# A change to a kernel

A Trainium2 kernel in Tile. Each change is traced through the code before it is run; then its result is given, and at the end why.

## The reference

~~~python
import jax, jax.numpy as jnp
from jax import lax
import numpy as np
D_MODEL = 1024
BATCH = 1
SEQ = 1024
DEPTH = 1
CHUNK = 64
POOL_GROUPS = 4
POOL_WINDOWS = (2, 4, 8, 16)
POOL_WIDTH = D_MODEL // 2
POOL_GROUP_DIM = POOL_WIDTH // POOL_GROUPS
SB_HEAD_DIM = 64
SB_HEADS = D_MODEL // 128
SB_WIDTH = SB_HEADS * SB_HEAD_DIM
SB_BLOCK = 128
MEM_LEN = 256
X_HEADS = 4
X_HEAD_DIM = D_MODEL // 16
X_WIDTH = X_HEADS * X_HEAD_DIM
N_BRANCHES = 3
D_FF = -(-8 * D_MODEL // (3 * 256)) * 256
RMS_EPS = 1e-6
IN_WIDTH = POOL_WIDTH + 3 * SB_WIDTH + X_WIDTH + N_BRANCHES * D_MODEL
kernel_name = "hybrid_pool_stickbreak_memx_block"
def rmsnorm(x, g):
    xf = x.astype(jnp.float32)
    y = xf * lax.rsqrt(jnp.mean(xf * xf, axis=-1, keepdims=True) + RMS_EPS) * g.astype(jnp.float32)
    return y.astype(x.dtype)
def pool_mixer(p, w_mix, scale):
    b, s, _ = p.shape
    pg = p.astype(jnp.float32).reshape(b, s, POOL_GROUPS, POOL_GROUP_DIM)
    c = jnp.concatenate([jnp.zeros((b, 1, POOL_GROUPS, POOL_GROUP_DIM), jnp.float32),
                         jnp.cumsum(pg, axis=1)], axis=1)
    windows = jnp.array(POOL_WINDOWS, jnp.int32)
    t1 = jnp.arange(1, s + 1, dtype=jnp.int32)[:, None]
    lo = jnp.maximum(t1 - windows[None, :], 0)
    g_idx = jnp.arange(POOL_GROUPS, dtype=jnp.int32)[None, :]
    c_lo = c[:, lo, g_idx]
    count = jnp.minimum(t1, windows[None, :]).astype(jnp.float32)
    mixed = (c[:, 1:] - c_lo) / count[None, :, :, None] - pg
    mixed = mixed.astype(p.dtype)
    y = jnp.einsum('bsgc,gcd->bsgd', mixed, w_mix)
    return y.reshape(b, s, POOL_WIDTH) * scale
def stick_breaking_attention(q, k, v):
    b, s, h, dh = q.shape
    nb = s // SB_BLOCK
    scale = 1.0 / float(np.sqrt(dh))
    kf = k.astype(jnp.float32).transpose(0, 2, 1, 3)
    vf = v.astype(jnp.float32).transpose(0, 2, 1, 3)
    qb = q.astype(jnp.float32).transpose(0, 2, 1, 3).reshape(b, h, nb, SB_BLOCK, dh)
    qb = qb.transpose(2, 0, 1, 3, 4)
    key_pos = jnp.arange(s, dtype=jnp.int32)[None, :]
    def one_block(args):
        q_blk, bi = args
        z = jnp.einsum('bhqd,bhkd->bhqk', q_blk, kf) * scale
        qpos = bi * SB_BLOCK + jnp.arange(SB_BLOCK, dtype=jnp.int32)[:, None]
        mask = key_pos < qpos
        log1m = jnp.where(mask, jax.nn.log_sigmoid(-z), 0.0)
        excl = lax.cumsum(log1m, axis=3, reverse=True) - log1m
        a = jnp.where(mask, jnp.exp(jax.nn.log_sigmoid(z) + excl), 0.0)
        return jnp.einsum('bhqk,bhkd->bhqd', a, vf)
    out = lax.map(one_block, (qb, jnp.arange(nb, dtype=jnp.int32)))
    out = out.transpose(1, 0, 3, 2, 4).reshape(b, s, h * dh)
    return out.astype(q.dtype)
def memory_cross_attention(q, mem_n, w_mem_kv):
    b, s = q.shape[:2]
    m = mem_n.shape[1]
    kv = (mem_n @ w_mem_kv).reshape(b, m, 2, X_HEADS, X_HEAD_DIM)
    mk, mv = kv[:, :, 0], kv[:, :, 1]
    scores = jnp.einsum('bshd,bmhd->bhsm', q.astype(jnp.float32), mk.astype(jnp.float32))
    p = jax.nn.softmax(scores / float(np.sqrt(X_HEAD_DIM)), axis=-1)
    out = jnp.einsum('bhsm,bmhd->bshd', p, mv.astype(jnp.float32))
    return out.reshape(b, s, X_WIDTH).astype(q.dtype)
def setup_inputs(seed: int = 0) -> dict:
    key = jax.random.key(seed)
    ks = jax.random.split(key, 20)
    f32 = jnp.float32
    def nrm(k, shape, fan_in):
        return jax.random.normal(k, shape, f32) * (fan_in ** -0.5)
    def gain(k, shape):
        return 1.0 + 0.02 * jax.random.normal(k, shape, f32)
    L = DEPTH
    return {
        "x": jax.random.normal(ks[0], (BATCH, SEQ, D_MODEL), f32),
        "mem": jax.random.normal(ks[1], (BATCH, MEM_LEN, D_MODEL), f32),
        "norm_mix_pre": gain(ks[2], (L, D_MODEL)),
        "w_in": nrm(ks[3], (L, D_MODEL, IN_WIDTH), D_MODEL),
        "w_pool_mix": nrm(ks[4], (L, POOL_GROUPS, POOL_GROUP_DIM, POOL_GROUP_DIM), POOL_GROUP_DIM),
        "pool_scale": gain(ks[5], (L, POOL_WIDTH)),
        "w_pool_o": nrm(ks[6], (L, POOL_WIDTH, D_MODEL), POOL_WIDTH),
        "w_sb_o": nrm(ks[7], (L, SB_WIDTH, D_MODEL), SB_WIDTH),
        "norm_mem": gain(ks[8], (L, D_MODEL)),
        "w_mem_kv": nrm(ks[9], (L, D_MODEL, 2 * X_WIDTH), D_MODEL),
        "w_x_o": nrm(ks[10], (L, X_WIDTH, D_MODEL), X_WIDTH),
        "w_out": nrm(ks[11], (L, D_MODEL, D_MODEL), D_MODEL),
        "norm_mix_post": gain(ks[12], (L, D_MODEL)),
        "norm_ffn_pre": gain(ks[13], (L, D_MODEL)),
        "w_ffn_in": nrm(ks[14], (L, D_MODEL, 2 * D_FF), D_MODEL),
        "w_ffn_out": nrm(ks[15], (L, D_FF, D_MODEL), D_FF),
        "norm_ffn_post": gain(ks[16], (L, D_MODEL)),
    }
def reference(x, mem, norm_mix_pre, w_in, w_pool_mix, pool_scale, w_pool_o, w_sb_o,
              norm_mem, w_mem_kv, w_x_o, w_out, norm_mix_post, norm_ffn_pre,
              w_ffn_in, w_ffn_out, norm_ffn_post):
    b, s, d = x.shape
    h = x
    for l in range(DEPTH):
        n = rmsnorm(h, norm_mix_pre[l])
        proj = n @ w_in[l]
        o0 = POOL_WIDTH
        o1 = o0 + 3 * SB_WIDTH
        o2 = o1 + X_WIDTH
        p_in = proj[..., :o0]
        qkv = proj[..., o0:o1].reshape(b, s, 3, SB_HEADS, SB_HEAD_DIM)
        xq = proj[..., o1:o2].reshape(b, s, X_HEADS, X_HEAD_DIM)
        gates = jax.nn.sigmoid(proj[..., o2:].astype(jnp.float32)).reshape(b, s, N_BRANCHES, d)
        y_pool = pool_mixer(p_in, w_pool_mix[l], pool_scale[l]) @ w_pool_o[l]
        y_sb = stick_breaking_attention(qkv[:, :, 0], qkv[:, :, 1], qkv[:, :, 2]) @ w_sb_o[l]
        mem_n = rmsnorm(mem, norm_mem[l])
        y_x = memory_cross_attention(xq, mem_n, w_mem_kv[l]) @ w_x_o[l]
        merged = (gates[:, :, 0] * y_pool.astype(jnp.float32)
                  + gates[:, :, 1] * y_sb.astype(jnp.float32)
                  + gates[:, :, 2] * y_x.astype(jnp.float32)).astype(h.dtype)
        h = h + rmsnorm(merged @ w_out[l], norm_mix_post[l])
        n2 = rmsnorm(h, norm_ffn_pre[l])
        gu = n2 @ w_ffn_in[l]
        ff = (jax.nn.silu(gu[..., :D_FF]) * gu[..., D_FF:]) @ w_ffn_out[l]
        h = h + rmsnorm(ff, norm_ffn_post[l])
    return h
_drawn_inputs = setup_inputs
def setup_inputs(seed=0):
    import zlib
    import numpy as np
    out = dict(_drawn_inputs(seed))
    spreads = {}
    factors = {'norm_mix_pre': 2.971,
     'pool_scale': 11.564,
     'norm_mem': 8.0,
     'norm_mix_post': 3.515,
     'norm_ffn_pre': 3.311,
     'norm_ffn_post': 17.547}
    for name, (base, spread) in spreads.items():
        noise = np.random.default_rng([zlib.crc32(name.encode()), seed]).standard_normal(out[name].shape)
        drawn = base * np.exp(spread * noise) if base else spread * noise
        out[name] = __import__('jax').numpy.asarray(drawn.astype(out[name].dtype))
    for name, factor in factors.items():
        out[name] = (out[name] * factor).astype(out[name].dtype)
    return out
~~~

## The kernel

This version passes the check below. Parts that the changes do not touch are left out, as marked.

~~~python
from contextlib import ExitStack
import concourse.bass as bass
import concourse.tile as tile
from concourse import mybir
from concourse.masks import make_identity
from concourse._compat import with_exitstack
F32 = mybir.dt.float32
F32R = mybir.dt.float32r
AF = mybir.ActivationFunctionType
ALU = mybir.AluOpType
PSUM = bass.MemoryType.PSUM
P = 128
D = 1024
KT = D // P
S = 1024
C = 512
NC = S // C
MEM = 256
NH = 8
HD = 64
XH = 4
DFF = 2816
NFF = DFF // P
EPS = 1e-6
SCALE = 0.125
LEAD = 8
HOLD = 3
EARLY = 3
PAIRED = 6
FILL_FIRST = 4
FILL_LAST = 8
TB = C // P
G_PRE, G_MEM, G_FPRE, G_POOL = 0, 8, 16, 24
@with_exitstack
def hybrid_block(
    ctx: ExitStack,
    tc: tile.TileContext,
    x: bass.AP,
    x_rows: bass.AP,
    mem: bass.AP,
    gains: bass.AP,
    post: bass.AP,
    w_pool: bass.AP,
    w_pool_l: bass.AP,
    w_q: bass.AP,
    w_k: bass.AP,
    w_v: bass.AP,
    w_xq: bass.AP,
    w_gate: bass.AP,
    w_mix: bass.AP,
    w_pool_o: bass.AP,
    w_sb_o: bass.AP,
    w_mk: bass.AP,
    w_mv: bass.AP,
    w_x_o: bass.AP,
    w_out: bass.AP,
    w_ffn_in: bass.AP,
    w_ffn_out: bass.AP,
    out: bass.AP,
):
    nc = tc.nc
    const = ctx.enter_context(tc.tile_pool(name="const", bufs=1))
    act = ctx.enter_context(tc.tile_pool(name="act", bufs=32))
    wpool = ctx.enter_context(tc.tile_pool(name="w", bufs=6))
    ap_ = ctx.enter_context(tc.tile_pool(name="a", bufs=16))
    b1p = ctx.enter_context(tc.tile_pool(name="b1", bufs=8))
    b2p = ctx.enter_context(tc.tile_pool(name="b2", bufs=8))
    cp = ctx.enter_context(tc.tile_pool(name="c", bufs=12))
    dp = ctx.enter_context(tc.tile_pool(name="d", bufs=6))
    rp = ctx.enter_context(tc.tile_pool(name="r", bufs=4))
    small = ctx.enter_context(tc.tile_pool(name="small", bufs=3))
    dram = ctx.enter_context(tc.tile_pool(name="dram", bufs=1, space=bass.MemoryType.DRAM))
    pa = ctx.enter_context(tc.tile_pool(name="pa", bufs=3, space=PSUM))
    pz = ctx.enter_context(tc.tile_pool(name="pz", bufs=2, space=PSUM))
    pt = ctx.enter_context(tc.tile_pool(name="pt", bufs=2, space=PSUM))
    pv = ctx.enter_context(tc.tile_pool(name="pv", bufs=1, space=PSUM))
    def t_act():
        return act.tile([P, C], F32R, tag="act", name="act")
    def t_a(dt=F32):
        return ap_.tile([P, C], dt, tag="a", name="a")
    def t_b1(dt=F32):
        return b1p.tile([P, C], dt, tag="b1", name="b1")
    def t_b2(dt=F32):
        return b2p.tile([P, C], dt, tag="b2", name="b2")
    def t_c(dt=F32):
        return cp.tile([P, C + 16], dt, tag="c", name="c")
    def t_d(dt=F32):
        return dp.tile([P, C + 16], dt, tag="d", name="d")
    def t_g():
        return small.tile([P, C], F32, tag="g", name="g", bufs=2)
    def t_r(dt=F32):
        return rp.tile([P, C + 16], dt, tag="r", name="r")
    def load(dst, src, queue=nc.sync):
        if dst.dtype == F32R and queue is not nc.gpsimd:
            dst, src = dst.bitcast(F32), src.bitcast(F32)
        tc.keep_in_program_order(queue.dma_start(dst, src))
    def ps_a():
        return pa.tile([P, C], F32, tag="pa", name="pa")
    def ps_z():
        return pz.tile([P, C], F32, tag="pz", name="pz")
    def ps_t():
        return pt.tile([P, C], F32, tag="pt", name="pt")
    def ps_v():
        return pv.tile([P, C], F32, tag="pv", name="pv")
    g_sb = const.tile([P, 28], F32, name="g_sb")
    nc.gpsimd.dma_start(g_sb, gains)
    ident = const.tile([P, P], F32, name="ident")
    make_identity(nc, ident)
    ones = const.tile([P, P], F32, name="ones")
    nc.vector.memset(ones, 1.0)
    mhalf = const.tile([P, 4], F32, name="mhalf")
    nc.vector.memset(mhalf, -0.5)
    zero = const.tile([P, 1], F32, name="zero")
    nc.vector.memset(zero, 0.0)
    warm = const.tile([P, 1], F32, name="warm")
# ... lines 116 to 119 left out
    rcnt = const.tile([P, 16], F32, name="rcnt")
    for k in range(16):
        nc.gpsimd.memset(rcnt[:, k : k + 1], 1.0 / (16 - k))
    def gain(base, k):
        return g_sb[:, base + k : base + k + 1]
    def split(src, n=C, lo=nc.vector, into=None):
        ws = wpool.tile([P, C], F32, tag="ws", name="ws", bufs=3)
        load(ws[:, :n], src)
        if into is None:
            wh = wpool.tile([P, C], F32R, tag="wh", name="wh", bufs=5)
            wl = wpool.tile([P, C], F32R, tag="wl", name="wl", bufs=5)
        else:
            wh, wl = into(), into()
        with tc.high_priority():
            nc.scalar.copy(wh[:, :n], ws[:, :n])
            lo.tensor_sub(wl[:, :n], ws[:, :n], wh[:, :n].bitcast(F32))
        return wh, wl
    def mm3(ps, lh, ll, rh, rl, first, last, onto=False):
        nc.tensor.matmul(ps, lh, rh, start=first, stop=False, skip_group_check=onto)
        nc.tensor.matmul(ps, lh, rl, start=False, stop=False, skip_group_check=onto)
        nc.tensor.matmul(ps, ll, rh, start=False, stop=last, skip_group_check=onto)
    def split_ps(hi, lo, ps):
        nc.scalar.copy(hi, ps)
        nc.vector.tensor_sub(lo, ps, hi.bitcast(F32))
    def inv_root(v, n):
        r = small.tile([P, 4], F32, tag="rc", name="rc")
        nc.gpsimd.tensor_tensor(r[:, :n], v[:, :n], mhalf[:, :n], ALU.pow)
        return r
    def rms_rows(ssum, width, pc, dst):
# ... lines 149 to 153 left out
        v = small.tile([P, 4], F32, tag="rv", name="rv")
        nc.vector.tensor_scalar(v[:, :nb], pc[:, :nb], 1.0 / D, EPS, ALU.mult, ALU.add)
        r = inv_root(v, nb)
        diag = t_r()
        for b in range(nb):
            nc.vector.tensor_scalar(
# ... lines 160 to 166 left out
    xgl = [[None] * NC for _ in range(KT)]
    ssum = [t_r()[:, :C] for _ in range(NC)]
    pp = [[ps_a(), ps_a()], [ps_a(), ps_z()], [ps_z(), ps_v()], [None, None]]
    w_units = [None] * KT
    def pool_step(k):
        wh, wl = w_units[k]
        for g in range(3):
            for c in range(NC):
                gs = slice(g * P, (g + 1) * P)
                mm3(pp[g][c], wh[:, gs], wl[:, gs], xgh[k][c], xgl[k][c], k == 0, k == KT - 1)
    xs = []
    for k in range(KT):
        for c in range(NC):
            if c == 0:
                xr = act.tile([P, C], F32, tag="act", name="act")
                xs.append(xr)
            else:
                xr = t_d()[:, :C]
            load(xr, x[k, c])
            if c == 0:
                w_units[k] = split(w_pool[k], 3 * P)
            nc.scalar.activation(xgh[k][c], xr, AF.Copy, scale=gain(G_PRE, k))
            xgl[k][c] = (t_b1 if k < 4 else t_b2)(F32R)
            nc.vector.scalar_tensor_tensor(
                xgl[k][c], xr, gain(G_PRE, k), xgh[k][c].bitcast(F32), ALU.mult, ALU.subtract
# ... lines 192 to 200 left out
    HK = KT // 2
    A = {n: [None] * HK for n in ("11", "12", "21", "22", "S1", "S2", "S3", "S4")}
    def parts(src, hi, lo, eng=nc.vector):
        nc.scalar.copy(hi, src)
        eng.tensor_sub(lo, src, hi.bitcast(F32))
        return hi, lo
    def normed_x(k, c, t, kept=False):
        if not kept:
            load(t, x[k, c])
        nc.vector.scalar_tensor_tensor(t, t, gain(G_PRE, k), rbc[c], ALU.mult, ALU.mult)
        return t
# ... lines 212 to 216 left out
    for q in range(4):
        h, l = t_act(), t_act()
        for i in range(2):
            k, s = 2 * q + i, slice(i * MEM, (i + 1) * MEM)
# ... lines 221 to 230 left out
    for c in range(NC):
        rb = t_r()[:, :C]
        rms_rows(ssum[c], C, pc[:, c * TB : (c + 1) * TB], rb)
        rbc.append(rb)
        pool_step(4 + c)
        if c == 1:
            first_mk = [split(w_mk[0, half]) for half in range(2)]
            first_gate = [t_g(), t_g()]
            for half in range(2):
                load(first_gate[half], w_gate[KT, half])
        else:
            for q in range(HK):
                A["11"][q] = parts(normed_x(q, 0, xs[q], True), t_act(), t_act())
    for q in range(4):
        sq = t_c()[:, :C]
# ... lines 246 to 253 left out
    for q in range(HK):
        A["12"][q] = parts(normed_x(q + HK, 0, xs[q + HK], True), t_act(), t_act())
    raw_d = [
        [dram.tile([P, C], F32, name=f"raw{g}{c}") for c in range(NC)] for g in range(4)
    ]
    pp[3] = [ps_a(), ps_a()]
    def keep_raw(g, c):
        t = t_c()[:, :C]
        nc.scalar.copy(t, pp[g][c])
        nc.gpsimd.dma_start(raw_d[g][c], t)
# ... lines 264 to 273 left out
    def project(src, m, cs=range(NC), lo=nc.vector, ps=ps_a):
        accs = {c: ps() for c in cs}
        for half in range(2):
            wh, wl = split(src[m, half], lo=lo)
            for c in cs:
                for q in range(4):
                    k, qs = half * 4 + q, slice(q * P, (q + 1) * P)
                    ah, al = A[("1", "2")[c] + ("1", "2")[half]][q]
                    mm3(accs[c], wh[:, qs], wl[:, qs], ah, al, k == 0, k == KT - 1)
        return accs
    def stack_k(ps, n, hi, lo):
        nc.scalar.copy(hi[0][:HD, :n], ps[:HD, :n])
        nc.scalar.copy(hi[1][HD:, :n], ps[HD:, :n])
        nc.vector.tensor_sub(lo[0][:HD, :n], ps[:HD, :n], hi[0][:HD, :n].bitcast(F32))
        nc.vector.tensor_sub(lo[1][HD:, :n], ps[HD:, :n], hi[1][HD:, :n].bitcast(F32))
        for t in (hi, lo):
            nc.gpsimd.dma_start(t[0][HD:, :n], t[0][:HD, :n])
            nc.gpsimd.dma_start(t[1][:HD, :n], t[1][HD:, :n])
    def split_v(ps, n_heads, dst, scale=None):
        v = dst.rearrange("p (a b d) -> p a b d", b=4, d=HD)[:, : n_heads // 2]
        pv_ = ps[:, : n_heads * HD].rearrange("p (a b d) -> p a b d", b=2, d=HD)
        if scale is None:
            nc.scalar.copy(v[:, :, 0:4:3, :], pv_)
            nc.vector.tensor_sub(v[:, :, 1:3, :], pv_, v[:, :, 0:4:3, :].bitcast(F32))
# ... lines 298 to 304 left out
    def add_halves(ps, n, e, dst):
        own, other = (slice(0, HD), slice(HD, P)) if e == 0 else (slice(HD, P), slice(0, HD))
        t = small.tile([P, MEM], F32, tag="t", name="t", bufs=2)
        nc.scalar.copy(t[own, :n], ps[other, :n])
        nc.vector.tensor_add(dst[own], ps[own, :n], t[own, :n])
    mkh = [t_c(F32R)[:, :C] for _ in range(2)]
    mkl = [t_c(F32R)[:, :C] for _ in range(2)]
    for p in range(2):
# ... lines 313 to 320 left out
        mk = small.tile([P, MEM], F32, tag="t", name="t", bufs=2)
        nc.vector.tensor_mul(mk, pk[:, :MEM], rmb[:, :MEM])
        stack_k(mk, MEM, hi, lo)
    mv = [t_c(F32R)[:, :C] for _ in range(2)]
    pmv = [ps_a(), ps_a()]
    for q in range(4):
        wh, wl = split(w_mv[q])
        for i in range(2):
            k, s = 2 * q + i, slice(i * MEM, (i + 1) * MEM)
            for b in range(2):
                bs = slice(b * P, (b + 1) * P)
                mm3(
                    pmv[b][:, :MEM], mnh[k][:, bs], mnl[k][:, bs], wh[:, s], wl[:, s],
                    k == 0, k == KT - 1,
                )
    for b in range(2):
        split_v(pmv[b], XH, mv[b], rm[:, b : b + 1])
    def w_parts(u, lo=nc.vector):
        wh = wpool.tile([P, C], F32R, tag="wh", name="wh", bufs=5)
        wl = wpool.tile([P, C], F32R, tag="wl", name="wl", bufs=5)
        return parts(u, wh, wl, lo)
    def product(ps, w, a, first=False):
        wh, wl = w
        for q in range(HK):
            qs = slice(q * P, (q + 1) * P)
            ah, al = A[a][q]
            mm3(ps, wh[:, qs], wl[:, qs], ah, al, first and q == 0, q == HK - 1, not first)
    def copied(ps):
        t = t_c()[:, :C]
        nc.scalar.copy(t, ps)
        return t
    def aside():
        if background:
            background.pop(0)()
    background = []
    def quarters(src, m):
        raw = [[None, None], [None, None]]
        for h, i in ((0, 0), (1, 0), (0, 1), (1, 1)):
            raw[h][i] = t_b2()
            load(raw[h][i], src[m + i, h])
        return raw
    def opening(raw, sink, other=ps_a):
        (b11, b12), (b21, b22) = raw
        X, Y = ps_a(), other()
        product(X, w_parts(b11), "11", True)
        p1 = copied(X)
        product(Y, w_parts(b21), "12", True)
        nc.vector.tensor_add(p1, Y, p1)
        sink(0, 0, p1)
        return X
    def pairs(jobs, raws=None):
        raws = raws or [jobs[0][0]()]
        ahead = len(raws)
        opened = [opening(raws[j], jobs[j][1], (ps_a, ps_z)[j]) for j in range(ahead)]
        for j, (_, sink) in enumerate(jobs):
            (b11, b12), (b21, b22) = raws[j]
            if len(raws) == j + 1 < len(jobs):
                raws.append(jobs[j + 1][0]())
            X, Y = opened[j], ps_a()
            t = b11
            nc.vector.tensor_sub(t, b12, t)
            product(Y, w_parts(t), "S1", True)
            s5 = copied(Y)
            aside()
            nc.vector.tensor_sub(t, b22, t)
            product(X, w_parts(t), "S2")
            s2 = copied(X)
            product(Y, w_parts(b22), "S4")
            nc.vector.tensor_add(s2, Y, s2)
            sink(0, 1, s2)
            aside()
            nc.vector.tensor_sub(b12, b22, b12)
            product(X, w_parts(b12), "S3")
            nc.vector.tensor_add(s5, X, s5)
            sink(1, 1, s5)
            nc.vector.tensor_sub(b21, b21, t)
            if len(opened) == j + 1 < len(jobs):
                opened.append(opening(raws[j + 1], jobs[j + 1][1]))
            product(X, w_parts(b21), "22")
            sink(1, 0, X)
            aside()
    gated = [
        [[dram.tile([P, C], F32, name=f"gt{b}{m}{c}") for c in range(NC)] for m in range(KT)]
        for b in range(3)
    ]
    def to_gate(b, m):
        def sink(c, i, t):
            u = t_g() if c == 1 and i == 0 else t
            nc.scalar.activation(u, t, AF.Sigmoid)
            nc.gpsimd.dma_start(gated[b][m + i][c], u)
        return sink
    gate_accs = {}
    def gate_step(t, half, c, w):
        wh, wl = w
        if half == 0:
            gate_accs[t, c] = ps_a()
        for q in range(HK):
            qs = slice(q * P, (q + 1) * P)
            ah, al = A[("1", "2")[c] + ("1", "2")[half]][q]
            mm3(
                gate_accs[t, c], wh[:, qs], wl[:, qs], ah, al,
                half == 0 and q == 0, half == 1 and q == HK - 1,
            )
        if half == 1:
            gt = t_g()
            nc.scalar.activation(gt, gate_accs.pop((t, c)), AF.Sigmoid)
            nc.gpsimd.dma_start(gated[t // KT][t % KT][c], gt)
    def early(m):
        for half in range(2):
            w = w_parts(first_gate[half]) if m == 0 else split(w_gate[KT + m, half])
            gate_step(KT + m, half, 0, w)
    early(0)
    sums, a22 = [None] * HK, [None] * HK
    for q in range(HK):
        room = t_d if q < 3 else t_r
        sums[q], a22[q] = normed_x(q, 1, room()[:, :C]), normed_x(q + HK, 1, room()[:, :C])
        nc.vector.tensor_add(sums[q], sums[q], a22[q])
        A["S1"][q] = parts(sums[q], t_act(), t_act())
    xq_raws = [quarters(w_xq, 0)]
    early(1)
    xq_raws.append(quarters(w_q, 0))
    early(2)
    for q in range(HK):
        nc.vector.tensor_sub(sums[q], sums[q], xs[q])
        A["S2"][q] = parts(sums[q], t_a(F32R), t_a(F32R))
    for q in range(HK):
        u = xs[q + HK]
        nc.vector.tensor_sub(u, u, sums[q])
        A["S4"][q] = parts(u, t_a(F32R), t_a(F32R))
    for q in range(HK):
        nc.vector.tensor_sub(sums[q], a22[q], sums[q])
        A["S3"][q] = parts(sums[q], t_b1(F32R), t_b1(F32R))
    for q in range(HK):
        A["22"][q] = parts(a22[q], t_act(), t_act())
    def part_tiles(name, n):
        return [
            [[dram.tile([P, C], F32R, name=f"{name}{p}{c}{i}") for i in range(2)] for c in range(NC)]
            for p in range(n)
        ]
    xq_d, q_d, k_d = part_tiles("xq", 2), part_tiles("q", 4), part_tiles("k", 4)
    def to_parts(dst, m):
        def sink(c, i, t):
            hi, lo = parts(t, t_d(F32R)[:, :C], t_d(F32R)[:, :C])
            for u, d in zip((hi, lo), dst[m + i][c]):
                nc.gpsimd.dma_start(d, u)
        return sink
    def stacked(dst, src, e):
        r = slice(e * HD, (e + 1) * HD)
        load(dst[:HD], src[e][r])
        load(dst[HD:], src[1 - e][r])
    def twice(dst, src, e):
        for half in (slice(0, HD), slice(HD, P)):
            load(dst[half], src[e * HD : (e + 1) * HD])
    xo_d = [
        [[dram.tile([P, C], F32R, name=f"xo{p}{c}{i}") for i in range(2)] for c in range(NC)]
        for p in range(2)
    ]
    def scores(h, t2):
        if t2 == 0:
            xq[h] = [t_r(F32R)[:, :C] for _ in range(NC)]
            for c in range(NC):
                stacked(xq[h][c], xq_d[h // 2][c], h % 2)
        ms = slice(h % 2 * MEM, (h % 2 + 1) * MEM)
        z, ew = ps_z(), t_c()[:, :C]
        st = small.tile([P, 8], F32, tag="st", name="st")
        for i in range(2):
            b, zs = 2 * (t2 % 2) + i, slice(i * MEM, (i + 1) * MEM)
            q = xq[h][t2 // 2][:, b * P : (b + 1) * P]
            nc.tensor.matmul(z[:, zs], q, mkh[h // 2][:, ms], start=True, stop=False)
            nc.tensor.matmul(z[:, zs], q, mkl[h // 2][:, ms], start=False, stop=True)
            nc.vector.reduce_max(st[:, i : i + 1], z[:, zs], axis=mybir.AxisListType.X)
# ... lines 492 to 503 left out
    def recalled(h, ew, dst):
        ptr = ps_t()
        for i in range(2):
            for b in range(2):
# ... lines 508 to 511 left out
                )
        ah, al = t_d(F32R)[:, :C], t_d(F32R)[:, :C]
        split_ps(ah, al, ptr)
        po = ps_v()
# ... lines 516 to 525 left out
    def recall(n):
        def step():
            h, t2 = units[n]
            if n == 0:
                ready[0] = scores(*units[0])
            if n % 8 == 0:
                xo[:] = [t_g() for _ in range(NC)]
            if n + 1 < len(units):
                ready[n + 1] = scores(*units[n + 1])
            recalled(h, ready.pop(n), xo[t2 // 2][:, (t2 % 2) * MEM : (t2 % 2 + 1) * MEM])
            if n % 8 == 7:
                for c in range(NC):
                    oh, ol = parts(xo[c], t_d(F32R)[:, :C], t_d(F32R)[:, :C])
                    nc.gpsimd.dma_start(xo_d[h // 2][c][0], oh)
                    nc.gpsimd.dma_start(xo_d[h // 2][c][1], ol)
        return step
    ph = [[None] * NC for _ in range(4)]
    pl = [[None] * NC for _ in range(4)]
    ph_d = part_tiles("ph", 4)
    def pooled(g, c):
        def step():
            win = 2 << g
            p_in = t_c()
            load(p_in[:, :C], raw_d[g][c])
            if c == 1:
                nc.vector.memset(p_in[:, C:], 0.0)
            else:
                load(p_in[:, C:], raw_d[g][1][:, :16])
                nc.vector.tensor_mul(p_in[:, C:], p_in[:, C:], rbc[1][:, :16])
            nc.vector.tensor_mul(p_in[:, :C], p_in[:, :C], rbc[c])
            s = p_in
            step_, width = 1, C + 16
            while step_ < win:
                width -= step_
                nxt = t_c()
                nc.vector.tensor_add(nxt[:, :width], s[:, :width], s[:, step_ : step_ + width])
                s = nxt
                step_ *= 2
            e = slice(C - win + 1, C)
            if c == 1:
                fix = small.tile([P, 16], F32, tag="fix", name="fix")
                nc.vector.tensor_mul(fix[:, : win - 1], s[:, e], rcnt[:, 17 - win :])
            mixed = s[:, :C]
            nc.vector.scalar_tensor_tensor(
                mixed, mixed, 1.0 / win, p_in[:, :C], ALU.mult, ALU.subtract
            )
            if c == 1:
                nc.vector.tensor_sub(mixed[:, e], fix[:, : win - 1], p_in[:, e])
            mh, ml = parts(mixed, t_d(F32R)[:, :C], t_d(F32R)[:, :C])
            pm = ps_v()
            gs = slice(g * P, (g + 1) * P)
            mm3(pm, mix_h[:, gs], mix_l[:, gs], mh, ml, True, True)
            hi, lo = t_d(F32R)[:, :C], t_d(F32R)[:, :C]
            nc.scalar.activation(hi, pm, AF.Copy, scale=gain(G_POOL, g))
            nc.vector.scalar_tensor_tensor(
                lo, pm, gain(G_POOL, g), hi.bitcast(F32), ALU.mult, ALU.subtract
            )
            for t, d in zip((hi, lo), ph_d[g][c]):
                nc.gpsimd.dma_start(d, t)
        return step
    heads = {}
    def fetch(p, c):
        if c == 0:
            heads[p] = [[[None] * NC for _ in range(2)] for _ in range(3)]
        qst, kh, kl = heads[p]
        for e in range(2):
            for tiles in (qst, kh, kl):
                tiles[e][c] = t_c(F32R)[:, :C]
            stacked(qst[e][c], q_d[p][c], e)
            twice(kl[e][c], k_d[p][c][1], e)
            twice(kh[e][c], k_d[p][c][0], e)
        if p % 2 == 0 and c == 1:
            for j in range(KT - 1, -1, -1):
                v = v_sb[j][p // 2] = t_a(F32R)
                load(v, v_d[j][p // 2])
    mix_h, mix_l = split(w_mix)
    v_sb = [[None, None] for _ in range(KT)]
    v_d = [
        [dram.tile([P, C], F32R, name=f"v{j}{h}") for h in range(2)] for j in range(KT)
    ]
    def second_q():
        background.extend(recall(n) for n in range(len(units)))
        background.extend(pooled(g, c) for g in range(4) for c in (1, 0))
        background.append(lambda: fetch(0, 0))
        return quarters(w_q, 2)
    pairs(
        [
            (None, to_parts(xq_d, 0)),
            (None, to_parts(q_d, 0)),
            (second_q, to_parts(q_d, 2)),
        ],
        xq_raws,
    )
    pairs([(lambda m=m: quarters(w_k, m), to_parts(k_d, m)) for m in (0, 2)])
    W = C // 2
    raw = [[[None, None], [None, None]], [[None, None], [None, None]]]
    for h, i in ((0, 0), (1, 0), (0, 1), (1, 1)):
        for j in range(2):
            raw[h][i][j] = t_b2()
            for q in range(2):
                load(
# ... lines 627 to 629 left out
    def v_product(banks, ws, a, first=False):
        for b in range(TB):
            ps = banks[b // 2][:, (b % 2) * W : (b % 2 + 1) * W]
            bs = slice(b * P, (b + 1) * P)
            for k in range(HK):
                ah, al = A[a][k]
                wh, wl = ws[k // 2]
                qs = slice((k % 2) * W, (k % 2 + 1) * W)
                mm3(
                    ps, ah[:, bs], al[:, bs], wh[:, qs], wl[:, qs],
                    first and k == 0 and b % 2 == 0, k == HK - 1, not first or b % 2 == 1,
                )
    def two(us):
        return [w_parts(u) for u in us]
    def to_values(c, i, ts):
        for b in range(TB):
            t = t_d(F32R)[:, :C]
            split_v(ts[b // 2][:, (b % 2) * W : (b % 2 + 1) * W], 4, t)
            nc.gpsimd.dma_start(v_d[c * TB + b][i], t)
    def sub2(dst, x_, y_):
        for j in range(2):
            nc.vector.tensor_sub(dst[j], x_[j], y_[j])
    (b11, b12), (b21, b22) = raw
    X, Y = [ps_a(), ps_a()], [ps_a(), ps_z()]
    v_product(Y, two(b21), "12", True)
    p2 = [copied(t) for t in Y]
    aside()
    v_product(X, two(b11), "11", True)
    for i in range(2):
        nc.vector.tensor_add(p2[i], X[i], p2[i])
    to_values(0, 0, p2)
    aside()
    sub2(b11, b12, b11)
    v_product(Y, two(b11), "S1", True)
    s5 = [copied(t) for t in Y]
    aside()
    sub2(b11, b22, b11)
    v_product(X, two(b11), "S2")
    s2 = [copied(t) for t in X]
    aside()
    v_product(Y, two(b22), "S4")
    for i in range(2):
        nc.vector.tensor_add(s2[i], Y[i], s2[i])
    to_values(0, 1, s2)
    aside()
    sub2(b12, b22, b12)
    v_product(X, two(b12), "S3")
    for i in range(2):
        nc.vector.tensor_add(s5[i], X[i], s5[i])
    to_values(1, 1, s5)
    aside()
    sub2(b21, b21, b11)
    v_product(X, two(b21), "22")
    to_values(1, 0, X)
    pairs([(lambda m=m: quarters(w_gate, m), to_gate(0, m)) for m in range(0, PAIRED, 2)])
    while background:
        aside()
    for q in range(HK):
        u = normed_x(q, 1, t_d()[:, :C])
        A["21"][q] = parts(u, t_act(), t_act())
    later = [
        (b * KT + m, half, c)
        for b in range(3)
        for m in range(PAIRED if b == 0 else 0, KT)
        for half in range(2)
        for c in range(1 if b == 1 and m < EARLY else 0, NC)
    ]
    gate_units = list(dict.fromkeys((t, half) for t, half, _ in later))
    gate_w = {}
    def gate_load():
        if gate_units:
            t, half = gate_units.pop(0)
            ws = wpool.tile([P, C], F32, tag="ws", name="ws", bufs=3)
            load(ws, w_gate[t, half])
            gate_w[t, half] = ws
    def fill(n):
        for _ in range(n):
            t, half, c = later.pop(0)
            if gate_w[t, half].__class__ is not tuple:
                gate_w[t, half] = w_parts(gate_w[t, half])
                gate_load()
            gate_step(t, half, c, gate_w[t, half])
    for _ in range(3):
        gate_load()
    def sticks(qst, kh, kl, t2, e):
        att = {}
        carry = {}
        for c in range(t2 // 2, NC):
            rows = {}
            for i in (2 * t2, 2 * t2 + 1):
                qb = qst[e][i // 4][:, (i % 4) * P : (i % 4 + 1) * P]
                lo = (i % 4) * P if c == i // 4 else 0
                z = ps_z()
                nc.tensor.matmul(z[:, lo:], qb, kl[e][c][:, lo:], start=True, stop=False)
                nc.tensor.matmul(z[:, lo:], qb, kh[e][c][:, lo:], start=False, stop=True)
                sg, rest = t_b2(), t_a()
                nc.scalar.activation(rest[:, lo:], z[:, lo:], AF.Sigmoid, scale=-SCALE)
                nc.scalar.activation(sg[:, lo:], z[:, lo:], AF.Sigmoid, scale=SCALE)
                if c == i // 4:
                    for t, at, fill in ((rest, lo, 1.0), (sg, lo, 0.0)):
                        nc.gpsimd.affine_select(
                            t[:, at : at + P], t[:, at : at + P], [[1, P]], ALU.is_gt, fill,
                            base=0, channel_multiplier=-1,
                        )
                rows[i] = lo, sg, rest
            for i, (lo, sg, rest) in rows.items():
                ex = t_r()
                start = 1.0 if c == i // 4 else carry[i][:, C : C + 1]
                if c == i // 4:
                    nc.gpsimd.memset(ex[:, lo : lo + 1], 1.0)
                else:
                    nc.gpsimd.tensor_copy(ex[:, lo : lo + 1], start)
                nc.vector.tensor_tensor_scan(
                    ex[:, lo + 1 : C + 1], rest[:, lo:], zero.broadcast_to([P, C - lo]), start,
                    ALU.mult, ALU.add,
                )
# ... lines 746 to 750 left out
    def values(t2, e, h, att, dst):
        po = ps_v()
        for j2 in range(t2, 4):
# ... lines 754 to 756 left out
            for j in (2 * j2 + 1, 2 * j2):
                rows = [i for i in (2 * t2, 2 * t2 + 1) if j >= i]
                for n, i in enumerate(rows):
# ... lines 760 to 763 left out
                    )
                blocks.append((j, col, len(rows) * P))
                col += len(rows) * P
            ah, al = t_d(F32R), t_d(F32R)
            split_ps(ah[:, :col], al[:, :col], ptr[:, :col])
            for n, (j, at, wd) in enumerate(blocks):
                vs = v_sb[j][h // 4][:, (h % 4) * P : (h % 4 + 1) * P]
                last = j2 == 3 and n == 1
                nc.tensor.matmul(
                    po[:, :wd], vs, al[:, at : at + wd], start=j2 == t2 and n == 0, stop=False
                )
                nc.tensor.matmul(po[:, :wd], vs, ah[:, at : at + wd], start=False, stop=last)
        add_halves(po, MEM, e, dst)
    fill(FILL_FIRST)
    inside = len(later) - FILL_LAST
    done = filled = 0
    share = [15, 11, 7, 3]
# ... lines 781 to 783 left out
    def stick_unit(p, t2, e):
        if (t2, e) == (0, 0):
            fetch(p, 1)
        if (t2, e) == (2, 0) and p < 3:
            fetch(p + 1, 0)
        return sticks(*heads[p], t2, e)
    ahead = stick_unit(*units[0])
    for n, (p, t2, e) in enumerate(units):
        att = ahead
        if n + 1 < len(units):
            ahead = stick_unit(*units[n + 1])
        if e == 0 and t2 == 0:
            for c in range(NC):
                o_sb[p][c] = t_b1()
# ... lines 798 to 803 left out
    def w_merge(m):
        x_unit = split(w_x_o[m // 2], lo=nc.gpsimd) if m % 2 == 0 else merge_w[-1][0]
        merge_w.append(
            (x_unit, split(w_sb_o[m], lo=nc.gpsimd), split(w_pool_o[m], lo=nc.gpsimd))
        )
    merge_w = []
    fill(len(later))
    for c in range(NC):
        for g in range(4):
# ... lines 813 to 819 left out
    for c in range(NC):
        for p in range(4):
            oh[p][c] = t_c(F32R)[:, :C]
            ol[p][c] = t_c(F32R)[:, :C] if c == 0 else t_b2(F32R)
            nc.scalar.copy(oh[p][c], o_sb[p][c])
            nc.vector.tensor_sub(ol[p][c], o_sb[p][c], oh[p][c].bitcast(F32))
# ... lines 826 to 834 left out
    for m in range(KT):
        if m + 1 < KT:
            w_merge(m + 1)
        else:
            early = [split(w_out[0, k], lo=nc.gpsimd) for k in range(2)]
        (xwh, xwl), (wh, wl), (pwh, pwl) = merge_w[m]
        for c in range(NC):
# ... lines 842 to 850 left out
            for q in range(2):
                qs = slice(q * 256 + (m % 2) * P, q * 256 + (m % 2 + 1) * P)
                xh, xl = xo[2 * c + q]
                mm3(px, xwh[:, qs], xwl[:, qs], xh, xl, q == 0, q == 1)
            gt = [t_d()[:, :C] for _ in range(3)]
            for b in range(3):
                load(gt[b], gated[b][m][c])
# ... lines 858 to 861 left out
            nc.vector.tensor_add(gt[1], gt[1], gt[2])
            mgh[m][c], mgl[m][c] = t_act(), t_act()
            nc.scalar.copy(mgh[m][c], gt[1])
            nc.vector.tensor_sub(mgl[m][c], gt[1], mgh[m][c].bitcast(F32))
    def mean_squares(st, v, n):
        nc.gpsimd.tensor_tensor(v[:, :n], st[:, :n], st[:, n : 2 * n], ALU.add)
        nc.gpsimd.tensor_scalar(v[:, :n], v[:, :n], EPS, None, ALU.add)
    hid_d = [[dram.tile([P, C], F32, name=f"hid{t}{h}") for h in range(2)] for t in range(KT)]
# ... lines 870 to 872 left out
    for c in range(NC):
        st = small.tile([P, 8], F32, tag="st1", name="st1")
        for h in range(2):
            ps = [ps_a(), ps_a(), ps_a(), ps_v()] if h == 0 else [ps_z(), ps_z(), ps_t(), ps_t()]
            for k in range(KT):
                wh, wl = early[k] if c == h == 0 and k < 2 else split(w_out[h, k], lo=nc.gpsimd)
                if c == 0 and k == 4:
                    g_post[0][h] = t_r()[:, :C]
                    load(g_post[0][h], post[0:1, h * C : (h + 1) * C].broadcast_to([P, C]))
                for b in range(TB):
                    bs = slice(b * P, (b + 1) * P)
                    mm3(ps[b], mgh[k][c][:, bs], mgl[k][c][:, bs], wh, wl, k == 0, k == KT - 1)
            for b in range(TB):
                t = hid[c * TB + b][h] = t_a()
                nc.vector.tensor_mul(t, ps[b], g_post[0][h])
                sq = t_d()[:, :C]
                nc.scalar.activation(
                    sq, ps[b], AF.Square, scale=1.0 / 32, accum_out=st[:, h * TB + b : h * TB + b + 1]
                )
        v = small.tile([P, 4], F32, tag="rv", name="rv")
        mean_squares(st, v, TB)
        r = inv_root(v, TB)
        st = small.tile([P, 8], F32, tag="st1", name="st1")
        for b in range(TB):
            for h in range(2):
# ... lines 898 to 900 left out
                nc.vector.scalar_tensor_tensor(t, t, r[:, b : b + 1], xr, ALU.mult, ALU.add)
                sq = t_d()[:, :C]
                nc.scalar.activation(
                    sq, t, AF.Square, scale=1.0 / 32, accum_out=st[:, h * TB + b : h * TB + b + 1]
                )
                nc.gpsimd.dma_start(hid_d[c * TB + b][h], t)
        v = small.tile([P, 4], F32, tag="rv", name="rv")
# ... lines 908 to 910 left out
        for b in range(TB):
            for h in range(2):
                hn[b][h] = t_b2()
                nc.vector.tensor_scalar(
                    hn[b][h], hid[c * TB + b][h], r[:, b : b + 1], None, ALU.mult
                )
        def normed(k, tile_):
            pn = ps_z() if c == 0 else ps_t() if k // HK == 0 else ps_v()
            for b in range(TB):
                nc.tensor.transpose(
                    pn[:, b * P : (b + 1) * P], hn[b][k // 4][:, (k % 4) * P : (k % 4 + 1) * P], ident
                )
            raw = tile_()[:, :C]
            nc.scalar.activation(raw, pn, AF.Copy, scale=gain(G_FPRE, k))
            return raw
        if c == 0:
            for k in range(KT):
                raw1[k] = normed(k, t_b1 if k < HK else t_c)
                A["11" if k < HK else "12"][k % HK] = parts(raw1[k], t_act(), t_act())
    def b_half(j, half, up=0, tile_=t_b2):
        u = tile_()
        load(u, w_ffn_in[2 * j + up, half])
        return u
    def opening(j, hold=True, lo=nc.vector):
        X = ps_a() if hold else ps_z()
        Z = ps_z() if j < LEAD else ps_t()
        product(X, split(w_ffn_in[2 * j, 0], lo=lo), "11", True)
        p1 = copied(X)
        product(Z, split(w_ffn_in[2 * j, 1], lo=lo), "12", True)
        g1 = p1 if hold else t_c()[:, :C]
        nc.vector.tensor_add(g1, Z, p1)
        nc.scalar.activation(g1, g1, AF.Silu)
        if hold:
            return X, g1
        d = [dram.tile([P, C], F32, name=f"open{j}_{i}") for i in range(2)]
        nc.gpsimd.dma_start(d[0], p1)
        nc.gpsimd.dma_start(d[1], g1)
        return None, d
# ... lines 949 to 951 left out
    with tc.high_priority():
        for q in range(HK):
            s[q], a22[q] = normed(q, t_a), normed(q + HK, t_d)
            nc.vector.tensor_add(s[q], s[q], a22[q])
            A["S1"][q] = parts(s[q], t_act(), t_act())
        for q in range(HK):
            nc.vector.tensor_sub(s[q], s[q], raw1[q])
            A["S2"][q] = parts(s[q], t_act(), t_act())
        for q in range(HK):
            u = raw1[q + HK]
            nc.vector.tensor_sub(u, u, s[q])
            A["S4"][q] = parts(u, t_a(F32R), t_a(F32R))
        for q in range(HK):
            nc.vector.tensor_sub(s[q], a22[q], s[q])
            A["S3"][q] = parts(s[q], t_b1(F32R), t_b1(F32R))
        for q in range(HK):
            A["22"][q] = parts(a22[q], t_a(F32R), t_a(F32R))
    HF = NFF // 2
    ff_d = {
        n: [dram.tile([P, C], F32, name=f"ff{n}_{k}") for k in range(HF)]
        for n in ("11", "12", "21", "22", "S1", "S2", "S3", "S4")
    }
    def keep(n, k, t):
        nc.gpsimd.dma_start(ff_d[n][k], t)
    def halves(j):
        return [[b_half(j, i, u) for u in range(2)] for i in range(2)]
    def added(ps, t):
        u = t_c()[:, :C]
        nc.vector.tensor_add(u, ps, t)
        return u
    raw = halves(0)
    for j in range(NFF):
        (b11, b12), (b21, b22) = raw
        X, g1 = opened[j]
        if X is None:
            d = g1
            p1, g1 = t_c()[:, :C], t_c()[:, :C]
            load(p1, d[0])
            load(g1, d[1])
        held = X is not None
        if not held:
            X = ps_a()
# ... lines 994 to 1000 left out
        Y = ps_z()
        t = wpool.tile([P, C], F32, tag="ws", name="ws", bufs=3)
# ... lines 1003 to 1005 left out
        nc.vector.tensor_sub(t, b22, t)
        product(X, w_parts(t), "S2", not held)
        s2 = copied(X) if held else added(X, p1)
        product(Y, w_parts(b22), "S4")
# ... lines 1010 to 1015 left out
        nc.vector.tensor_sub(b21, b21, t)
        if j + 1 < NFF and j + 1 >= LEAD:
            opened.append(opening(j + 1))
        product(X, w_parts(b21), "22")
        g2 = t_d()[:, :C]
        if held:
            nc.scalar.activation(g2, X, AF.Silu)
# ... lines 1023 to 1030 left out
        else:
            keep("12", k, f1)
            keep("22", k, f2)
            u3 = t_d()[:, :C]
            nc.vector.tensor_sub(u3, u1, u2)
            keep("S3", k, u3)
# ... lines 1037 to 1039 left out
            keep("S2", k, u1)
            u4 = t_d()[:, :C]
            nc.vector.tensor_sub(u4, f1, u1)
            keep("S4", k, u4)
    X = [ps_a(), ps_a(), ps_a(), ps_v()]
    Y = [ps_z(), ps_z(), ps_t(), ps_t()]
    slots = [t_a] * 12 + [lambda: act.tile([P, C], F32, tag="act", name="act")] * 32
    wu = {}
    def w_raw(i, h, k):
        if (i, h, k) not in wu:
            u = slots.pop()()
            load(u, w_ffn_out[i * HF + k, h])
            wu[i, h, k] = u
        return wu[i, h, k]
    T = [None] * HF
# ... lines 1055 to 1075 left out
    def a_of(n, k):
        u = t_b2()
        load(u, ff_d[n][k])
        return parts(u, t_d(F32R)[:, :C], t_d(F32R)[:, :C])
    def out_product(banks, a, b, first=False):
        for k in range(HF):
            ah, al = a_of(a, k)
            wh, wl = w_parts(b_of(b, k))
            for i in range(TB):
                bs = slice(i * P, (i + 1) * P)
                mm3(banks[i], ah[:, bs], al[:, bs], wh, wl, first and k == 0, k == HF - 1, not first)
    def add_bank(t, ps):
        nc.vector.tensor_add(t, ps, t)
# ... lines 1089 to 1103 left out
    for h in range(2):
        g_post[1][h] = t_r()[:, :C]
        load(g_post[1][h], post[1:2, h * C : (h + 1) * C].broadcast_to([P, C]))
    def residual(t):
        res = [t_b2(), t_b2()]
        for h in range(2):
            load(res[h], hid_d[t][h])
        return res
    def finish(t, first_ps, res):
        st = small.tile([P, 8], F32, tag="st1", name="st1")
        for h in (1, 0):
            src = first_ps if h == 0 and first_ps is not None else y[t][h]
            sq = t_d()[:, :C]
            nc.scalar.activation(sq, src, AF.Square, scale=1.0 / 32, accum_out=st[:, h : h + 1])
            if src is not y[t][h]:
                y[t][h] = t_c()[:, :C]
            nc.vector.tensor_mul(y[t][h], src, g_post[1][h])
        v = small.tile([P, 4], F32, tag="rv", name="rv")
# ... lines 1122 to 1131 left out
    for k in range(HF):
        u = t_b2()
        load(u, ff_d["22"][k])
        room = [t_act() if k < 8 else t_a(F32R) for _ in range(4)]
        last.append((parts(u, *room[:2]), parts(b_of("T4", k), *room[2:])))
        if k < TB:
            finish(k, None, residual(k))
# ... lines 1139 to 1148 left out
_INS = [
    "x", "x_rows", "mem", "gains", "post", "w_pool", "w_pool_l", "w_q", "w_k", "w_v", "w_xq", "w_gate", "w_mix", "w_pool_o",
    "w_sb_o", "w_mk", "w_mv", "w_x_o", "w_out", "w_ffn_in", "w_ffn_out",
]
def kernel(**inputs):
# ... lines 1154 to 1157 left out
    def columns(w):
        return w.reshape(2, 4, P, -1, P).transpose(3, 0, 2, 1, 4).reshape(-1, 2, P, C)
    def rows(w, per):
        return w.reshape(-1, P, w.shape[1] // (P * per), P * per).transpose(2, 1, 0, 3).reshape(w.shape[1] // (P * per), P, -1)
    def vec(g):
        return g.reshape(-1, P).T
# ... lines 1164 to 1169 left out
    arrays = {
# ... lines 1171 to 1186 left out
        "w_xq": columns(w_in[:, o1:o2]),
        "w_gate": columns(w_in[:, o2:]),
        "w_mix": a["w_pool_mix"][0].transpose(1, 0, 2).reshape(P, C),
        "w_pool_o": rows(a["w_pool_o"][0], 1),
# ... lines 1191 to 1200 left out
    for name in _INS:
        v = np.ascontiguousarray(arrays[name])
        feeds[f"in_{name}_dram"] = v
        args.append(
            nc.dram_tensor(
# ... lines 1206 to 1208 left out
    args.append(nc.dram_tensor("out_0_dram", (KT, P, D), F32, kind="ExternalOutput").ap())
# ... lines 1210 to 1215 left out
~~~

## The check

Each version is built for the chip and then run in the instruction-level simulator with its race detector on. The run must end, and the outputs must be finite and agree with the reference within bounds. A version can fail by a data race, a semaphore race, a deadlock, NaN or inf, wrong values, a read of memory that it has not written, or a refusal by the build. The simulator fills memory that was never written with NaN and refuses most reads of bytes that still belong to an earlier tile. Tile gives a tile its slot at its first write; tiles of one tag take their slots in the order in which the code first writes them, while other ready work may be reordered; a deadlock over slots is found when the kernel is built.

## Change 1, to the kernel above

~~~diff
--- before.py
+++ after.py
@@ -25,7 +25,7 @@
 SCALE = 0.125
 LEAD = 8
 HOLD = 3
-EARLY = 3
+EARLY = 4
 PAIRED = 6
 FILL_FIRST = 4
 FILL_LAST = 8
@@ -368,14 +368,16 @@
         nc.vector.tensor_add(p1, Y, p1)
         sink(0, 0, p1)
         return X
-    def pairs(jobs, raws=None):
+    def pairs(jobs, raws=None, beside_last=None):
         raws = raws or [jobs[0][0]()]
         ahead = len(raws)
         opened = [opening(raws[j], jobs[j][1], (ps_a, ps_z)[j]) for j in range(ahead)]
         for j, (_, sink) in enumerate(jobs):
             (b11, b12), (b21, b22) = raws[j]
-            if len(raws) == j + 1 < len(jobs):
+            if len(raws) == j + 1 and j + 1 < len(jobs):
                 raws.append(jobs[j + 1][0]())
+            elif beside_last is not None:
+                beside_last()
             X, Y = opened[j], ps_a()
             t = b11
             nc.vector.tensor_sub(t, b12, t)
@@ -571,7 +573,7 @@
             )
             if c == 1:
                 nc.vector.tensor_sub(mixed[:, e], fix[:, : win - 1], p_in[:, e])
-            mh, ml = parts(mixed, t_d(F32R)[:, :C], t_d(F32R)[:, :C])
+            mh, ml = parts(mixed, t_r(F32R)[:, :C], t_r(F32R)[:, :C])
             pm = ps_v()
             gs = slice(g * P, (g + 1) * P)
             mm3(pm, mix_h[:, gs], mix_l[:, gs], mh, ml, True, True)
@@ -681,12 +683,15 @@
     sub2(b21, b21, b11)
     v_product(X, two(b21), "22")
     to_values(1, 0, X)
-    pairs([(lambda m=m: quarters(w_gate, m), to_gate(0, m)) for m in range(0, PAIRED, 2)])
+    a21 = []
+    pairs(
+        [(lambda m=m: quarters(w_gate, m), to_gate(0, m)) for m in range(0, PAIRED, 2)],
+        beside_last=lambda: a21.extend(normed_x(q, 1, t_b2()) for q in range(HK)),
+    )
+    for q in range(HK):
+        A["21"][q] = parts(a21[q], t_act(), t_act())
     while background:
         aside()
-    for q in range(HK):
-        u = normed_x(q, 1, t_d()[:, :C])
-        A["21"][q] = parts(u, t_act(), t_act())
     later = [
         (b * KT + m, half, c)
         for b in range(3)
@@ -694,6 +699,7 @@
         for half in range(2)
         for c in range(1 if b == 1 and m < EARLY else 0, NC)
     ]
+    later[:2 * NC] = sorted(later[: 2 * NC], key=lambda n: (n[2], n[1]))
     gate_units = list(dict.fromkeys((t, half) for t, half, _ in later))
     gate_w = {}
     def gate_load():
~~~

### Trace

1. The diff, hunk by hunk.
 a. `EARLY` goes from 3 to 4. It is an input to the `later` list, whose entries write `gated[1][m][0]`.
 b. `pairs` gains `beside_last`, called when no further raws are appended; its condition is rewritten.
 c. In `pooled`, `mh, ml` move from tag "d" (6 slots) to tag "r" (4 slots). The shape is still [P, C+16] sliced to C, F32R.
 d. `normed_x(q, 1, ...)` for A["21"] moves into the last gate job, in tag "b2" (8 slots). The `parts` into tag "act" now come before the background drain.
 e. The first 2*NC = 4 entries of `later` are sorted by (c, half), which changes the use of gate weights and of "pa" banks.

2. Hunk b, trips by hand. The gate call has jobs m = 0, 2, 4 and starts with one raw.
 - j=0: len(raws)=1 equals 1 and 1<3, so a raw is appended.
 - j=1: 2 equals 2 and 2<3, so a raw is appended.
 - j=2: 3 equals 3 but 3<3 fails, so `beside_last()` runs once.
 The rewritten condition equals the chained one. In the first `pairs` call j=0 has two raws, the test fails, and `beside_last is not None` is false. `a21` ends with exactly 4 entries, which matches `a21[q]` for q in 0..3.

3. Can the four new "b2" tiles stall? First writes in order are 4 for job 0, 4 for job 1, 4 for job 2 (written at j=1), then 4 for `a21` (written at j=2). At j=2 the raws of job 2 hold 4 slots. The raws of job 1 were last read by `w_parts(b21)` in the tail of j=1, and no sync load written after the `a21` loads feeds that tail. `load` keeps queue program order, so `a21` loads wait only on earlier work. The slots then free at `parts(a21[q], ...)`, which comes before any `sg` of `sticks`. That space holds: 4+4 = 8.

4. What does `normed_x` read at that point? `load(t, x[k, c])` fills the whole [P, C] tile, and `rbc[1]` is a live "r" tile written by `rms_rows`. The background also reads `rbc[1]` in `pooled`, so its slot is held until those readers end. Both are reads and create no conflict. The vector operand `t` is F32 in SBUF, which is legal there.

5. Slots of tag "r" for hunk c. `rbc[0]` and `rbc[1]` hold 2 of 4. `sums[3]` and `a22[3]` are last read by the parts of S3 and "22", before `pairs` starts. `xq[h]` takes two per head during the recalls, last read by the head's last `scores`. The background has 16 recalls if `units` there is 4 heads by 4 values of t2 (its line is not printed), then 8 pooled steps, then `fetch(0, 0)`. Pooled steps therefore follow every recall, and `mh, ml` take the two slots that `xq` leaves. Each pair ends at the `mm3` into `pm`, with no later "r" tile needed for that product. The next step waits, but not in a cycle.

6. Is the background drained before `sticks` needs "r"? Asides after `second_q` number 3+3, then 6 for w_k, 6 around the v products, and 9 for the gates: 27 against 25. `while background` after the parts is then empty or short, so the moved A["21"] parts cross no pooled step of weight.

7. Tag "act" for A["21"]. A["11"], "12", "S1" and "22" make 32 of 32. S1's last reader is `product(Y, w_parts(t), "S1", True)` in the last gate job, written before the parts. Eight slots become free and A["21"] takes eight. This closes.

8. Hunk e. `later` begins with b=0, m=6: (6,0,0), (6,0,1), (6,1,0), (6,1,1). The sort gives (6,0,0), (6,1,0), (6,0,1), (6,1,1). Half 0 still precedes half 1 for each c, so `gate_accs[t, c] = ps_a()` comes before its use and `pop` follows. The start flag is on half 0, q 0. `gate_units` is still (6,0), (6,1), and on. `fill` converts (6,0), then (6,1), and reuses both tuples for c=1. Two wh and two wl are held, out of 5 each. Three ws were preloaded and each conversion frees one before `gate_load` takes another. The order is sound.

9. Hunk a. Who writes each `gated[b][m][c]`?
 - b=0, m 0..5: `to_gate(0, m)` through the sinks, all c.
 - b=0, m 6, 7 and all of b=2: `later` with c from 0.
 - b=1, c=1: `later` for every m.
 - b=1, c=0, m<EARLY: omitted from `later` by `range(1 if b == 1 and m < EARLY else 0, NC)`, so left to `early(m)`.
 The printed calls are `early(0)`, `early(1)` and `early(2)`, each with `gate_step(KT + m, half, 0, w)`, so they write t = 8, 9, 10, which is `gated[1][0..2][0]`. Now `later` also omits t = 11, c = 0. Its count is 8 + (8+16) + 32 = 64, two below the earlier 66: the halves (11,0,0) and (11,1,0).

10. Could another line supply t = 11, c = 0? The diff adds no `early(3)`, and no hunk touches the calls. Between the definition of `early` and the A["S2"] loop no lines are left out. The later name `early = [split(w_out[0, k], ...)` is a list of weights, not a call. `fill(len(later))` only drains what the list contains. So `gated[1][3][0]`, its own DRAM tile named gt130, has no writer.

11. The reader is printed: in the merge, for m=3, c=0, `for b in range(3): load(gt[b], gated[b][m][c])` reads `gated[1][3][0]`. It is one [128, 512] F32 tile, 256 KiB, never written. The combining lines (858 to 861) are left out, but the load itself already is the fault and does not depend on schedule.

12. Remaining places. `inside = len(later) - FILL_LAST` becomes 60 - 8 = 52 after `fill(4)`. Lines 781 to 783 are left out, and the closing `fill(len(later))` empties the list in any case. The lines inside `sticks` are not touched.

13. Weighing. The slot moves, the new callback and the sort close. The gate tile of branch 1, block 3, first chunk is skipped by `later` and computed by no `early` call, then loaded in the merge on every schedule. The forecast is a read of memory never written. NaN reaching an output is only the later sign of the same fault.

Verdict before the run: it reads memory that it has not written, or goes out of bounds (chance of passing: 3 in 100).

### Result

The version produced NaN or inf.

~~~text
NonfiniteError: gt130_917 has 65536 nan elements, 100%
~~~

## Trying a fix

Steps 9 to 11 found this fault. `gt130_917` is `gated[1][3][0]`, and 65536 nan elements at 100% are all of its 128 by 512 values. A repair has to supply the missing producer; `early(3)` does so and keeps `EARLY = 4`.

~~~diff
--- before.py
+++ after.py
@@ -443,4 +443,5 @@
     xq_raws.append(quarters(w_q, 0))
     early(2)
+    early(3)
     for q in range(HK):
         nc.vector.tensor_sub(sums[q], sums[q], xs[q])
~~~

With `early(3)`, t = 11, c = 0 gets both halves from A["11"] and A["12"], and `later` supplies c = 1. Every gate tile then has one writer. With the new call passing through tags ws, wh, wl, pa and g, each is released by its own split, products, activation or store, and both raw sets already fit the 8 slots of b2. The remaining risk is a slot cycle or wrong value from the moved tiles that the NaN hid, which looks small. Chance of passing: 91 in 100.

The patched version passed the check.

The patched version passed, so the gate tile now has a producer and no further fault shows in the simulator; it was not run on a chip. The patch cures the fault by computing the missing gate, and `later` keeps `EARLY = 4`. It gives up no part of the change. The "r" slots, `beside_last` and the sort passed together, and no run tested any of them alone. Setting `EARLY` back to 3 would also give the tile a writer, through `later`, but it would take back that part of the change.

## Why change 1 failed

The rule comes from the check's description, by which unwritten memory is NaN, and from the code: `later` skips c = 0 of branch 1 for each m below `EARLY`, so every m below `EARLY` needs its own call `early(m)`. Before the change, `EARLY = 3` with three calls protected these lines.

A chip would be harmed too (not run): no instruction computes this gate, so the merge would take whatever bytes that DRAM tile held.

The trace in hindsight. The forecast named the right fault and the right tile, but its verdict was a read of unwritten memory, while the result is recorded as NaN or inf. Steps 9 to 11 decided it, and they hold: the list of writers, the absence of a fourth `early` call, and the load in the merge. The message shows the fault as NaN filling that very tile, not as a refused read and not first in an output. The recounts agree: 8 + 24 + 32 = 64 entries against 66, 60 - 8 = 52, and 27 asides against 25 background steps. Step 5 rested on the unprinted `units` line, which it said. The patched version keeps the "r" slots, the `beside_last` loads and the sorted `later`, so its pass settles those doubts for the simulator only.

To carry over. When a constant says how many pieces of work were done ahead and a later list skips that many, count the calls that actually do the early work and match each skipped index to a writer.
